# Final down-projection pair, last RMS norm and output store reworked into two token halves

A Trainium2 kernel in raw Bass, reviewed for correctness before it was run.

## The reference

~~~python
import math
import jax, jax.numpy as jnp
from jax import lax
import numpy as np
D_MODEL = 2048
BATCH = 1
SEQ = 512
DEPTH = 1
GRID_W = 64
HEAD_DIM = 128
MIX_WIDTH = D_MODEL
NA_WIDTH = MIX_WIDTH // 2
DA_WIDTH = MIX_WIDTH - NA_WIDTH
NA_HEADS = NA_WIDTH // HEAD_DIM
DA_HEADS = DA_WIDTH // HEAD_DIM
DA_QK_DIM = HEAD_DIM // 2
NA_WIN_ROWS_MAX = 8
NA_WIN_COLS = 16
T5_BUCKETS = 32
T5_MAX_DIST = 128
D_FF = -(-8 * D_MODEL // (3 * 256)) * 256
Q_BLOCK = 128
EPS = 1e-6
PROJ_WIDTH = 3 * NA_WIDTH + 2 * DA_HEADS * 2 * DA_QK_DIM + DA_WIDTH
kernel_name = "hybrid_na_diffattn_adaln_block"
def rms_norm(x, g):
    xf = x.astype(jnp.float32)
    y = xf * lax.rsqrt(jnp.mean(xf * xf, axis=-1, keepdims=True) + EPS)
    return (y * g.astype(jnp.float32)).astype(x.dtype)
def neighbourhood_attention(q, k, v, rpb):
    B, S, H, dh = q.shape
    rows = S // GRID_W
    kr = min(NA_WIN_ROWS_MAX, rows)
    kc = NA_WIN_COLS
    qg = q.reshape(B, rows, GRID_W, H, dh)
    kg = k.reshape(B, rows, GRID_W, H, dh)
    vg = v.reshape(B, rows, GRID_W, H, dh)
    r = jnp.arange(rows)
    row_start = jnp.clip(r - kr // 2, 0, rows - kr)
    key_rows = row_start[:, None] + jnp.arange(kr)[None, :]
    k_band = kg[:, key_rows]
    v_band = vg[:, key_rows]
    cidx = jnp.arange(GRID_W)
    col_start = jnp.clip(cidx - kc // 2, 0, GRID_W - kc)
    in_win = (cidx[None, :] >= col_start[:, None]) & (cidx[None, :] < col_start[:, None] + kc)
    rel_r = key_rows - r[:, None] + NA_WIN_ROWS_MAX - 1
    rel_c = jnp.clip(cidx[None, :] - cidx[:, None], -(kc - 1), kc - 1) + NA_WIN_COLS - 1
    bias = rpb.astype(jnp.float32)[:, rel_r[:, None, :, None], rel_c[None, :, None, :]]
    s = jnp.einsum('brqhd,brjkhd->bhrqjk', qg, k_band).astype(jnp.float32) * (dh ** -0.5)
    s = s + bias[None]
    s = jnp.where(in_win[:, None, :], s, -jnp.inf)
    p = jax.nn.softmax(s.reshape(B, H, rows, GRID_W, kr * GRID_W), axis=-1)
    p = p.reshape(B, H, rows, GRID_W, kr, GRID_W).astype(v.dtype)
    o = jnp.einsum('bhrqjk,brjkhd->brqhd', p, v_band)
    return o.reshape(B, S, H * dh)
def t5_bucket(rel):
    nb = T5_BUCKETS // 2
    ret = jnp.where(rel > 0, nb, 0)
    n = jnp.abs(rel)
    max_exact = nb // 2
    nf = jnp.maximum(n, 1).astype(jnp.float32)
    large = max_exact + (jnp.log(nf / max_exact) / math.log(T5_MAX_DIST / max_exact)
                         * (nb - max_exact)).astype(jnp.int32)
    large = jnp.minimum(large, nb - 1)
    return ret + jnp.where(n < max_exact, n, large)
def differential_attention(q, k, v, t5_table, lam):
    B, S, H, _, dq = q.shape
    nblk = S // Q_BLOCK
    kpos = jnp.arange(S)
    q_blocks = jnp.moveaxis(q.reshape(B, nblk, Q_BLOCK, H, 2, dq), 1, 0)
    starts = jnp.arange(nblk) * Q_BLOCK
    table = t5_table.astype(jnp.float32)
    scale = dq ** -0.5
    def block_fn(args):
        qb, start = args
        qpos = start + jnp.arange(Q_BLOCK)
        bias = jnp.transpose(table[t5_bucket(kpos[None, :] - qpos[:, None])], (2, 0, 1))
        s = jnp.einsum('bqhmd,bkhmd->bhmqk', qb, k).astype(jnp.float32) * scale
        s = s + bias[None, :, None]
        p = jax.nn.softmax(s, axis=-1)
        a = (p[:, :, 0] - lam * p[:, :, 1]).astype(v.dtype)
        return jnp.einsum('bhqk,bkhd->bqhd', a, v)
    o = lax.map(block_fn, (q_blocks, starts))
    return jnp.moveaxis(o, 0, 1).reshape(B, S, H, v.shape[-1])
def setup_inputs(seed: int = 0) -> dict:
    key = jax.random.key(seed)
    ks = jax.random.split(key, 20)
    f32 = jnp.float32
    D = D_MODEL
    nrm = lambda k, shape, s: jax.random.normal(k, shape, f32) * s
    return {
        "x": nrm(ks[0], (BATCH, SEQ, D), 1.0),
        "c": nrm(ks[1], (BATCH, D), 1.0),
        "w_ada": nrm(ks[2], (DEPTH, D, 6 * D), 0.5 * D ** -0.5),
        "b_ada": nrm(ks[3], (DEPTH, 6 * D), 0.01),
        "norm1_g": 1.0 + nrm(ks[4], (DEPTH, D), 0.02),
        "w_in": nrm(ks[5], (DEPTH, D, PROJ_WIDTH), D ** -0.5),
        "na_rpb": nrm(ks[6], (DEPTH, NA_HEADS, 2 * NA_WIN_ROWS_MAX - 1, 2 * NA_WIN_COLS - 1), 0.5),
        "na_out_g": 1.0 + nrm(ks[7], (DEPTH, NA_WIDTH), 0.02),
        "da_lambda": nrm(ks[8], (DEPTH, 4, DA_QK_DIM), 0.1),
        "da_subln_g": 1.0 + nrm(ks[9], (DEPTH, HEAD_DIM), 0.02),
        "t5_table": nrm(ks[10], (T5_BUCKETS, DA_HEADS), 0.5),
        "w_out": nrm(ks[11], (DEPTH, MIX_WIDTH, D), MIX_WIDTH ** -0.5),
        "norm2_g": 1.0 + nrm(ks[12], (DEPTH, D), 0.02),
        "w_gate": nrm(ks[13], (DEPTH, D, D_FF), D ** -0.5),
        "w_up": nrm(ks[14], (DEPTH, D, D_FF), D ** -0.5),
        "w_down": nrm(ks[15], (DEPTH, D_FF, D), D_FF ** -0.5),
        "final_g": 1.0 + nrm(ks[16], (D,), 0.02),
    }
def reference(x, c, w_ada, b_ada, norm1_g, w_in, na_rpb, na_out_g, da_lambda, da_subln_g,
              t5_table, w_out, norm2_g, w_gate, w_up, w_down, final_g):
    B, S, D = x.shape
    cs = jax.nn.silu(c)
    o1 = NA_WIDTH
    o2 = o1 + NA_WIDTH
    o3 = o2 + NA_WIDTH
    o4 = o3 + DA_HEADS * 2 * DA_QK_DIM
    o5 = o4 + DA_HEADS * 2 * DA_QK_DIM
    for layer in range(DEPTH):
        mod = cs @ w_ada[layer] + b_ada[layer]
        sh1, sc1, g1, sh2, sc2, g2 = jnp.split(mod, 6, axis=-1)
        h = rms_norm(x, norm1_g[layer]) * (1 + sc1[:, None]) + sh1[:, None]
        proj = h @ w_in[layer]
        na_q = proj[..., :o1].reshape(B, S, NA_HEADS, HEAD_DIM)
        na_k = proj[..., o1:o2].reshape(B, S, NA_HEADS, HEAD_DIM)
        na_v = proj[..., o2:o3].reshape(B, S, NA_HEADS, HEAD_DIM)
        da_q = proj[..., o3:o4].reshape(B, S, DA_HEADS, 2, DA_QK_DIM)
        da_k = proj[..., o4:o5].reshape(B, S, DA_HEADS, 2, DA_QK_DIM)
        da_v = proj[..., o5:].reshape(B, S, DA_HEADS, HEAD_DIM)
        na_o = rms_norm(neighbourhood_attention(na_q, na_k, na_v, na_rpb[layer]), na_out_g[layer])
        lam_init = 0.8 - 0.6 * math.exp(-0.3 * layer)
        lp = da_lambda[layer].astype(jnp.float32)
        lam = jnp.exp(jnp.sum(lp[0] * lp[1])) - jnp.exp(jnp.sum(lp[2] * lp[3])) + lam_init
        da_o = differential_attention(da_q, da_k, da_v, t5_table, lam)
        da_o = (rms_norm(da_o, da_subln_g[layer]) * (1.0 - lam_init)).reshape(B, S, DA_WIDTH)
        mix = jnp.concatenate([na_o, da_o], axis=-1) @ w_out[layer]
        x = x + g1[:, None] * mix
        h2 = rms_norm(x, norm2_g[layer]) * (1 + sc2[:, None]) + sh2[:, None]
        ff = (jax.nn.silu(h2 @ w_gate[layer]) * (h2 @ w_up[layer])) @ w_down[layer]
        x = x + g2[:, None] * ff
    return rms_norm(x, final_g)
_drawn_inputs = setup_inputs
def setup_inputs(seed=0):
    import zlib
    import numpy as np
    out = dict(_drawn_inputs(seed))
    spreads = {}
    factors = {'b_ada': 3.978,
     'norm1_g': 8.0,
     'na_out_g': 8.0,
     'da_lambda': 5.745,
     'da_subln_g': 8.0,
     't5_table': 2.825,
     'norm2_g': 8.0,
     'final_g': 2.906}
    for name, (base, spread) in spreads.items():
        noise = np.random.default_rng([zlib.crc32(name.encode()), seed]).standard_normal(out[name].shape)
        drawn = base * np.exp(spread * noise) if base else spread * noise
        out[name] = __import__('jax').numpy.asarray(drawn.astype(out[name].dtype))
    for name, factor in factors.items():
        out[name] = (out[name] * factor).astype(out[name].dtype)
    return out
~~~

## The kernel before

This version passed the check below.

Parts that the change does not touch are left out, as marked.

~~~python
import math
from contextlib import ExitStack
import numpy as np
import concourse.bass as bass
from concourse import mybir
from concourse.alu_op_type import AluOpType as ALU
F32 = mybir.dt.float32
F32R = mybir.dt.float32r
ACT = mybir.ActivationFunctionType
AX = mybir.AxisListType
P = 128
D = 2048
S = 512
KT = D // P
QB = S // P
NH = 16
NAH = 8
GW = 64
WIN = 16
RR, RC = 15, 31
GR = S // GW
TC = GW // QB
SUB = 8
SW = SUB * GR
NSUB = GW // SUB
NA_FROM = (5, 3, 1, 0)
NA_WIDTH = (3, 4, 4, 3)
NA_SKIP = (0, 0, 0, SW)
FF = 5632
FT = FF // P
CH = 4
FC = FT // CH
HALF = KT // 2
PW = HALF * P
PH = 7
HS = S // 2
NPL = 4
FS = FT - NPL
NF = 7
PLAIN0 = (0, FT - 2 * PH)
ST0 = 2 * PH
UPDATES = 3
EPS = 1e-6
LAM_INIT = 0.8 - 0.6 * math.exp(-0.3 * 0)
BIG = 1e30
LAG = 1
BW = 2 * (NAH - 1) * GW
RAW_A, RAW_B = 6, 4
FIRST = 2
KA, KB = 8, 6
ROWS = (2, 1, 1, 2, 1, 1, 2, 1, 1, 2, 1, 1)
NK = KA + KB
# ... lines 53 to 55 left out
AO = 8
ADA = {"na4": (6, -6), "da4": (4, 48 - 4 * (NAH + 1)), "da6": (4, 48 - 4 * (NAH + 1))}
ADA_O = 72
MIX_POOL = 12
# ... lines 60 to 62 left out
SHIFT = 4 * HALF
SD0 = DOWN0 + SHIFT
PD2 = SD0 + NF * HALF
PCOLS = PH * P
ORDER = ((0, 0), (0, 1), (1, 0), (1, 1))
BY_HALF = ((1, 0), (1, 1), (0, 0), (0, 1))
BY_TILE = ((0, 0), (1, 0), (0, 1), (1, 1))
RAW_OF = {(0, 0): 0, (0, 1): 2, (1, 0): 3, (1, 1): 1}
GRP0 = NH + KT // 2
PAD = 64
SPLIT_NO = {"A11": 0, "A22": 2, "S3": 3, "S2": 4, "S1": 5, "A12": 6, "S4": 8}
FORM_SLOT = {"A11": 0, "A22": 1, "S2": 0, "S3": 3, "S1": 4, "A12": 1, "S4": 3}
FIRST_SLOT = {"A11": 0, "A22": 4, "A12": 3, "S3": 1, "S2": 0, "S1": 4, "S4": 4}
FIRST_NO = {"A22": -1, "A12": 0, "A11": 3, "S3": 4, "S2": 5, "S1": 6, "S4": 8}
FORM_RAW = {"A11": 0, "A22": 3, "S2": 3, "S3": 0, "S1": 2, "A12": 1, "S4": 1}
# ... lines 78 to 82 left out
def layer(nc, x, c, w_ada, b_ada, norm1_g, w_first, w_in, rpb, na_g, lam_p, sub_g, t5, w_out, norm2_g, w_gu, w_down,
          final_g, out):
    ctx = ExitStack()
    with ctx:
        def sb(name, cols, dt=F32, parts=P):
            return ctx.enter_context(nc.sbuf_tensor(name, [parts, cols], dt))
        def sem(name):
            return ctx.enter_context(nc.semaphore(name))
        def bank(name):
            return ctx.enter_context(nc.psum_tensor(name, [P, S], F32))
        h_at = (nc.sbuf_base + 31) // 32 * 32
        H = sb("H", 2 * KT * S, F32R)
        H_hi, H_lo = H[:, 0:KT * S], H[:, KT * S:2 * KT * S]
        x_at = (nc.sbuf_base + 31) // 32 * 32
        X = sb("X", KT * S)
# ... lines 98 to 122 left out
        LINE = 128
# ... lines 124 to 130 left out
        TW = HALF * HS
# ... lines 132 to 149 left out
        PT = [[split_att[:, S * (2 * i + w):S * (2 * i + w + 1)] for w in range(2)] for i in range(2)]
# ... lines 151 to 163 left out
        rpb_d = nc.dram_tensor("rpb_d", [2 * PAD + NAH * RR * RC], F32, kind="Internal")
        t5_d = nc.dram_tensor("t5_d", [NAH, 1024], F32, kind="Internal")
        f_d = nc.dram_tensor("f_d", [FT, P, S], F32, kind="Internal")
        keys_d = nc.dram_tensor("keys_d", [NK, P, S], F32, kind="Internal")
        PS = ctx.enter_context(nc.psum_tensor("PS", [P, 2 * S], F32))
# ... lines 169 to 210 left out
        pool_sq, sq_added = sem("pool_sq"), sem("sq_added")
        na_scaled = sem("na_scaled")
        mix_hi, mix_ready, mix_ready_p = sem("mix_hi"), sem("mix_ready"), sem("mix_ready_p")
        x_new = sem("x_new")
        t_made, h2_hi = sem("t_made"), sem("h2_hi")
        mlp_ready = sem("mlp_ready")
        gated, f_made, f_hi = sem("gated"), sem("f_made"), sem("f_hi")
        t_step, t_hi, t_lo = sem("t_step"), sem("t_hi"), sem("t_lo")
        summed, p1_kept, b_kept, u_made = sem("summed"), sem("p1_kept"), sem("b_kept"), sem("u_made")
        c11_made, c12_made, c2_made, silu_made = sem("c11_made"), sem("c12_made"), sem("c2_made"), sem("silu_made")
        f_stored, f_ready = sem("f_stored"), sem("f_ready")
        early_in, f_in = [sem(f"early_in{i}") for i in range(2)], [sem(f"f_in{i}") for i in range(7)]
        e_in = [sem(f"e_in{i}") for i in range(2)]
        dve_passed, pool_passed = sem("dve_passed"), sem("pool_passed")
        y_made, y_out = sem("y_made"), sem("y_out")
        def blocks(ap):
            return ap.rearrange("p (q t) -> p q t", t=P)
        def w_parts(slot):
            if slot < 2:
                return W_hi[:, slot * PW:slot * PW + PW], W_lo[:, slot * PW:slot * PW + PW]
            return W2_hi[:, :], W2_lo[:, :]
        def form_parts(slot):
            if slot < 2:
                hi, lo = w_parts(slot)
                return hi.rearrange("p (k c) -> p k c", c=HS), lo.rearrange("p (k c) -> p k c", c=HS)
            c0 = (slot - 3) * 4 * S
            return [h[:, c0:c0 + 4 * S].rearrange("p (k c) -> p k c", c=S)[:, :, HS:S] for h in (H_hi, H_lo)]
        def raw_part(slot):
            return raw[:, slot * PW:slot * PW + PW]
        def raw_form(slot):
            return raw_part(slot).rearrange("p (k c) -> p k c", c=HS)
# ... lines 242 to 249 left out
        LAND = {"T2": T2, "T3": T3, "T4": T4, "H": (H_hi, H_lo, H_f), "T1": T1}
        IN_H = (("H", 4), ("H", 5), ("H", 6), ("H", 7))
        EARLY = (("T4", 0), ("T4", 1), ("T4", 2), ("T4", 3), ("T2", 0), ("T2", 1), ("T2", 2), ("T2", 3)) + IN_H\
            + (("T3", 0), ("T3", 1))
        LATE = tuple(("H", k) for k in (8, 9, 10, 11, 12, 13, 14, 0, 4, 5, 6, 7, 1, 2))
        LAST = (("T2", 0), ("T2", 1), ("T2", 2), ("T2", 3), ("T3", 0), ("T3", 1), ("T3", 2), ("T3", 3)) + IN_H\
            + (("T1", 0), ("T1", 1))
        HOMES = {"early": EARLY, "late": LATE, "last": LAST}
        ENDING = [(i, h, b) for h in (1, 0) for i in (HALF - 2, HALF - 1) for b in range(2)]
        def ending_no(n):
            return SD0 - 7 + n + 2 * (n >= 6)
        MOVED = tuple(j for j in range(2 * PH) if EARLY[j] != LATE[j])
        def f_home(where, j):
            name, k = where[j]
            return [a[:, k * S:k * S + S] for a in LAND[name]]
        RUNS = [("early", 0, 4), ("early", 4, 8), ("early", 8, 12), ("early", 12, 14),
# ... lines 266 to 271 left out
        def load_f(eng, r, n_used):
            kind, j0, j1 = RUNS[r]
            n = j1 - j0
            t0 = {"early": 0, "late": 0, "b1": ST0, "b2": ST0 + HALF, "last": PLAIN0[1]}[kind] + j0
            eng.wait_ge(used, n_used)
            eng.wait_ge(f_stored, 16 * (t0 + n))
            src = f_d.ap()[t0:t0 + n].rearrange("t p n -> p t n")
# ... lines 279 to 292 left out
        def b2_part(j):
            return [a[:, (HALF + j) * S:(HALF + j + 2) * S] for a in (H_hi, H_lo, H_f)]
        def down_no(c, i, q):
            return 4 * i + ((DOWN0, PD2)[c] + q)
        def plain_landed(slot, c, i):
            h = slot % 2
            k0, k2 = (1, 2)[h], (2, 1)[h]
            base = landings(slot, FT - 1 + GRP0)
            return 16 * k0 * i + (base + 16 * k0) if c == 0 else\
                 16 * k2 * i + (base + 16 * (k0 * HALF + HALF + k2))
        def form_landed(slot, f, shift):
            if not shift:
                return landings(slot, f + GRP0)
            return 16 * f + (landings(slot, FT - 1 + GRP0) + 16 * ((1, 2)[slot % 2] * HALF + 1 - FT))
        T_DONE = 6 * HALF
        def stage(u):
            e = (tail, gf)[u % 2]
            return e[:, 0:2 * S]
        def landings(slot, group):
            return 16 * group + 16 * (4, 4, 4, 4, 1 - NK, 1 - NK)[slot]
        SUM_PE = (5, 7, 9, 11, 13, 15)
        SUM_DVE = tuple(k for k in range(KT) if k not in SUM_PE)
        KEY_SLOTS = (0, 1, 4, 5)
        LATE_SLOTS = (2, 3, 0, 1)
        C_AFTER = (2, 3, 5, 9)
        def piece_no(p, w, each):
            return 4 * p + (HEAD0 + w) if each == 4 else 6 * p + w
        def pieces_of(p):
            return 4 if p < NK else 6
        PAIR1 = [(b, k) for k in range(HALF) for b in range(2)]
        PAIR2 = [(0, k) for k in range(HALF, HALF + LAG)]
# ... lines 324 to 326 left out
        PAIR_SRC = (0, 2, 1, 3)
        PAIR_MIX = [(0, 0), (0, 1), (1, 0), (1, 1)] + PAIR1[4:]
        def wait_before(eng, passed, what, value):
            eng.wait_ge(what, value)
            if not isinstance(value, int):
                eng.sem_inc(passed, 1)
        def backwards(ap):
            return blocks(ap)[:, :, ::-1]
        def q_tiles(ap, natural):
            if natural:
                return ap.rearrange("p (r c) -> p c r", r=GR)[:, ::-1, ::-1]
            return ap.rearrange("p (c r) -> p c r", r=GR)
        def key_subs(ap, natural):
            if natural:
                return ap.rearrange("p (r s c) -> p s r c", r=GR, s=NSUB)
# ... lines 342 to 361 left out
        def _(sp):
            def load(slot, src, cols):
                sp.dma_start(raw[:, slot * PW:slot * PW + cols], src).then_inc(raw_in[slot], 16)
            def load_head(p, w, each):
                piece = w + 2 * (each == 4 and w >= 2)
                if isinstance(p, int) and p < FIRST:
                    half, c0 = piece % 2, (3 * p + piece // 2) * P
                    sp.dma_start(blocks(raw[:, w * PW:w * PW + PW]),
                                 w_first[HALF * half:HALF * half + HALF, :, c0:c0 + P].rearrange("k p c -> p k c"))\
                        .then_inc(raw_in[w], 16)
                    return
                load(w, w_in[bass.ds(6 * p + (piece - 6 * FIRST), 1)].rearrange("a p n -> (a p) n"), PW)
            def load_key(p):
                sp.dma_start(key_land, keys_d.ap()[bass.ds(p, 1)].rearrange("a p n -> (a p) n")).then_inc(key_in, 16)
            def load_ada(half, u):
                sp.dma_start(adar[:, half * 1024:half * 1024 + 1024],
                             w_ada[bass.ds(64 + u, 1)].rearrange("a p n -> (a p) n")).then_inc(ada_in[half], 16)
            def load_mod(i):
                if i >= 4:
# ... lines 381 to 506 left out
            def load_tiles(slot, i, m0, t0, n):
                done = 0
                while done < n:
                    ch, k = divmod(t0 + done, FC)
                    some = min(n - done, FC - k)
                    sp.dma_start(raw[:, slot * PW + done * P:slot * PW + (done + some) * P],
                                 w_down[bass.ds((i + i if t0 == 0 else 2 * i) + (m0 + ch * KT), 1)].rearrange("a p n -> (a p) n")[:, k * P:(k + some) * P])\
                        .then_inc(raw_in[slot], 16)
                    done += some
            def load_plain(c, i, h, b):
# ... lines 517 to 529 left out
            for q in range(4):
                sp.wait_ge(lo_done, down_no(0, 0, q) + 1)
                load_plain(0, 1, *ORDER[q])
            with sp.Fori(2, HALF - 1) as i:
                for q in range(4):
                    sp.wait_ge(lo_done, down_no(0, i, q - 3))
                    load_plain(0, i, *BY_HALF[q])
            for n, (i, h, b) in enumerate(ENDING):
# ... lines 538 to 561 left out
            sp.wait_ge(lo_done, split_no(FT + HALF - 1, "S3", SHIFT))
            load_plain(1, 0, 0, 0)
            sp.wait_ge(lo_done, split_no(FT + HALF - 1, "S1", SHIFT))
            load_plain(1, 0, 0, 1)
            sp.wait_ge(summed, 4 * (FS + HALF))
            load_plain(1, 0, 1, 0)
            sp.wait_ge(lo_done, split_no(FT + HALF - 1, "S4", SHIFT))
            load_plain(1, 0, 1, 1)
            with sp.Fori(1, HALF - 1) as i:
                for q in range(4):
                    sp.wait_ge(lo_done, down_no(1, i, q - 3))
                    load_plain(1, i, *ORDER[q])
            for q in (0, 2, 1, 3):
                sp.wait_ge(lo_done, down_no(1, HALF - 2, 2 if q == 1 else q) + 1)
                load_plain(1, HALF - 1, *ORDER[q])
            for g in range(KT // 2):
                sp.wait_ge(y_made, 2 * g + 2)
                sp.dma_start(out[:, 2 * g * S:2 * (g + 1) * S], X[:, 2 * g * S:2 * (g + 1) * S]).then_inc(y_out, 16)
            sp.wait_ge(y_out, 16 * KT // 2)
        @block.tensor
        def _(pe):
            def tile(bank, w, j, src_hi, src_lo, k, start, stop):
                wh, wl = w[0][:, j * P:j * P + P], w[1][:, j * P:j * P + P]
                xh, xl = src_hi[:, k * S:k * S + S], src_lo[:, k * S:k * S + S]
                pe.matmul(bank[:, :], wh, xh, start=start, stop=False)
                pe.matmul(bank[:, :], wh, xl, start=False, stop=False)
                return pe.matmul(bank[:, :], wl, xh, start=False, stop=stop)
            def piece(n, slot, bank, src_hi, src_lo, kts, last_k, between=()):
                pe.wait_ge(lo_done, n + 1)
                for j, k in enumerate(kts):
                    if j in between:
                        between[j]()
                    mm = tile(bank, w_parts(slot), j, src_hi, src_lo, k, k == 0, k == last_k)
                mm.then_inc(used, 1)
            def pair(n, banks, ready, between1=(), between2=(), order1=PAIR1):
                for order, slots, n1, between in ((order1, (0, 2), n, between1), (PAIR2, (1, 2), n + 2, between2)):
                    seen = set()
                    for i, (b, k) in enumerate(order):
# ... lines 600 to 607 left out
                        if k % HALF == HALF - 1:
                            mm.then_inc(used, 1)
            def half_kts(h):
                return range(HALF * h, HALF * h + HALF)
            def scores(a, kind, q):
# ... lines 613 to 625 left out
                pe.matmul(out, qh[:, cols], kl[:, keys], start=False, stop=False)
                pe.matmul(out, ql[:, cols], kh[:, keys], start=False, stop=True).then_inc(scored, 1)
            def da_scores(a, t0, q):
                qh, ql, kh, kl = q_hi, q_lo, k_hi, k_lo
# ... lines 630 to 636 left out
                for m in range(2):
# ... lines 638 to 640 left out
                    pe.matmul(out, qh[r, cols], kl[r, :], start=False, stop=False)
                    pe.matmul(out, ql[r, cols], kh[r, :], start=False, stop=True).then_inc(scored, 1)
            def turn_v(a, kind):
                pe.wait_ge(v_out, a + 1)
# ... lines 645 to 869 left out
            with pe.Fori(NPL + 1, FT) as f:
                product_set(f)
            def down_pair(c, i, banks, banks_free, where, order=ORDER, f_wait=None):
                for q, (h, b) in enumerate(order):
                    opens, closes = (h, b) not in order[2:], (h, b) in order[2:]
                    if order == BY_TILE:
                        opens, closes = h == 0, h == 1
                    if opens:
                        banks_free(b)
                    pe.wait_ge(lo_done, down_no(c, i, q) + 1)
                    wh, wl = w_parts(q % 2)
                    for j in range(PH):
                        if f_wait and b == 0:
                            pe.wait_ge(f_ready, ready_no(f_wait, PH * h + j))
                        hi, lo = wh[:, j * P:j * P + P], wl[:, j * P:j * P + P]
                        xh, xl, _ = f_home(where, PH * h + j)
                        pe.matmul(banks[b][:, :], hi, xh, start=opens and j == 0, stop=False)
                        pe.matmul(banks[b][:, :], hi, xl, start=False, stop=False)
                        mm = pe.matmul(banks[b][:, :], lo, xh, start=False, stop=closes and j == PH - 1)
                    mm.then_inc(used, 1)
            OM = (Ob, Mb)
            def added(i, count):
                return lambda b: pe.wait_ge(x_new, 2 * i + (count - 3 + b))
            down_pair(0, 0, OM, lambda b: pe.wait_ge(u_made, 4 * FS - 3), EARLY, f_wait="early")
            down_pair(0, 1, Tb, lambda b: pe.wait_ge(u_made, 4 * FS - 3), EARLY, BY_HALF)
            pe.wait_ge(f_ready, 2 * PH + len(MOVED))
            with pe.Fori(1, HALF // 2 - 1) as j:
                down_pair(0, 2 * j, OM, added(2 * j, KT), LATE, BY_HALF)
                down_pair(0, 2 * j + 1, Tb, added(2 * j + 1, KT), LATE, BY_HALF)
            for n, (i, h, b) in enumerate(ENDING):
# ... lines 900 to 903 left out
                for j in range(PH):
# ... lines 905 to 908 left out
                    mm = pe.matmul(bank[:, :], lo, xh, start=False, stop=h == 0 and j == PH - 1, skip_group_check=True)
                mm.then_inc(used, 1)
            def down_set(f, first=False):
                pe.wait_ge(c11_made, nth(f) - 1)
# ... lines 913 to 920 left out
                if first:
                    pe.wait_ge(x_new, 2 * KT - 1)
                form(f, "S2", Tb[0], T2c, shift=SHIFT, first=first)
                pe.wait_ge(u_made, 4 * f - 4 * NPL)
                form(f, "S3", Sb[1], T3c, shift=SHIFT, first=first)
                pe.wait_ge(c12_made, 2 * f - 2 * NPL)
                form(f, "S1", Sb[0], T1c, reopen=True, shift=SHIFT, first=first)
                pe.wait_ge(p1_kept, nth(f))
                form(f, "A12", Pb[0], B21, start=False, reopen=True, low_first=True, shift=SHIFT, first=first,
                     ready=ready_no("b2", 6) if first else None)
                pe.wait_ge(c2_made, 2 * f - (2 * NPL - 2))
                form(f, "S4", Sb[0], B22, start=False, reopen=True, shift=SHIFT, first=first)
            down_set(FT, True)
            with pe.Fori(FT + 1, FT + HALF) as f:
                down_set(f)
            down_pair(1, 0, OM, lambda b: pe.wait_ge(x_new, 2 * KT + 2 * HALF - 2), LAST, f_wait="last")
            down_pair(1, 1, Tb, lambda b: pe.wait_ge(x_new, 3 * KT), LAST)
            with pe.Fori(1, HALF // 2 - 1) as j:
                down_pair(1, 2 * j, OM, added(2 * j, 3 * KT), LAST)
                down_pair(1, 2 * j + 1, Tb, added(2 * j + 1, 3 * KT), LAST)
            down_pair(1, HALF - 2, OM, added(HALF - 2, 3 * KT), LAST)
            down_pair(1, HALF - 1, Tb, added(HALF - 1, 3 * KT), LAST, BY_TILE)
            token_sum(2)
        @block.scalar
        def _(act):
            def split(n, slot, raw_slot, count, cols=PW, slot_free=2):
                act.wait_ge(raw_in[raw_slot], count)
                if slot_free:
                    act.wait_ge(used, n + (1 - slot_free))
                act.activation(w_parts(slot)[0][:, 0:cols], raw[:, raw_slot * PW:raw_slot * PW + cols],
                               ACT.Copy).then_inc(hi_done, 1)
            def split_head(p, w, each):
                split(piece_no(p, w, each), w % 2, w, landings(w, p))
            def exp(a, kind, q):
                maps = 1 if kind == "na" else 2
                for m in range(maps):
                    t = q * maps + m
                    act.wait_ge(biased, score_no(a, kind) + (t + 1))
                    e = na_scores(q) if kind == "na" else E0[q] if m == 0 else E1[q % 2]
                    act.activation(e, e, ACT.Exp, bias=nmax[:, t:t + 1], scale=-1.0, accum_out=rs[:, t:t + 1])\
                        .then_inc(exped, 1)
            def take_out(p, w, each, views, what, scale):
                act.wait_ge(used, piece_no(p, w, each) + 1)
                act.activation(*views, ACT.Copy, scale=scale).then_inc(what, 1)
            def take_q(p, each, kind):
                take_out(p, 1, each, q_views(kind, q_hi, Pb[0][:, :]), q_high, -q_scale(kind))
            def take_v4(p, kind):
                if kind == "na":
                    last = NSUB - 1
                    dst, src = key_subs(vT, False), key_subs(Pb[1][:, :], True)
                    act.wait_ge(used, piece_no(p, 3, 4) + 1)
                    act.activation(dst[:, 0], src[:, last], ACT.Copy).then_inc(v_part, 1)
                    take_out(p, 3, 4, (dst[:, 1:NSUB], src[:, 0:last]), v_out, 1.0)
                else:
                    take_out(p, 3, 4, (vT, Pb[1][:, :]), v_out, 1.0)
            def take_turned_na(a, g):
                act.wait_ge(turned, 4 * a + 2 * g + 2)
                if not isinstance(a, int) or a > 0:
                    act.wait_ge(weighed, 4 * a)
                act.activation(PN_hi[:, g * S:g * S + S], Tb[g][:, :], ACT.Copy).then_inc(t_high, 2)
            def take_turned(a, k):
                act.wait_ge(turned, 4 * a + (k + 1))
                if k >= 2 or not isinstance(a, int) or a > 0:
                    act.wait_ge(weighed, 4 * a + (k - 1))
                act.activation(PT[k % 2][0], Tb[k % 2][:, :], ACT.Copy).then_inc(t_high, 1)
            def take_v_high(a):
                act.wait_ge(v_turned, a + 1)
                act.activation(V_hi, Mb[:, :], ACT.Copy).then_inc(v_high, 1)
            def o_square(a):
                act.wait_ge(weighed, 4 * a + 4)
                act.activation(sq[:, 0:S], Ob[:, :], ACT.Square).then_inc(o_sq, 1)
            def inverse_root(width, log_sem, n, done):
                act.activation(root[:, :], Mb[:, :], ACT.Ln, bias=eps[:, 0:1], scale=1.0 / width).then_inc(log_sem, 1)
                act.wait_ge(log_sem, n)
                act.activation(rstd[:, :], root[:, :], ACT.Exp, scale=-0.5).then_inc(done, 1)
            def o_rooted(a):
                act.wait_ge(o_sum, a - (NAH - 1))
                inverse_root(P, o_log, a - (NAH - 1), o_rstd)
            def all_root(n, width):
                act.wait_ge(stat_made, n - 1) if n > 1 else act.wait_ge(sq_summed, len(SUM_PE) + 1)
                inverse_root(width, log_made, n, root_made)
            def token_root(n):
                act.wait_ge(x_new, KT if n == 3 else KT * (UPDATES + 1))
                act.activation(sq[:, 0:S], X[:, (KT - 1) * S:], ACT.Square).then_inc(last_sq, 1)
                if n == 3:
                    split_out(KT // 2, 2, 1, 3)
                act.wait_ge(stat_made, n - 1)
                inverse_root(D, log_made, n, root_made)
            def take_key(p):
                act.wait_ge(key_in, 16 * p + 16)
                act.activation(k_hi, key_land, ACT.Copy).then_inc(k_high, 1)
            def na_step4(p, pkind, a):
                split_head(p, 1, 4)
# ... lines 1014 to 1291 left out
            def t_high_down(u):
                for i, t in enumerate((T1, T3, T2, T4)):
                    act.wait_ge(t_step, T_DONE + 4 * u + 1 + i)
                    act.activation(t[0][:, u * HS:u * HS + HS], t[2][:, u * HS:u * HS + HS], ACT.Copy).then_inc(t_hi, 1)
            def split_ending(n):
                i, h, b = ENDING[n]
# ... lines 1298 to 1332 left out
            def keep_p1_down(f):
                act.wait_ge(used, form_no(f, 1, SHIFT))
                act.wait_ge(c12_made, 2 * f - 2 * NPL)
                act.activation(p1s, Pb[0][:, 0:S], ACT.Copy).then_inc(p1_kept, 1)
            def down_set(f, last=False):
                split_form(f, "S3", summed, 4 * f + (1 - 4 * NPL), form_no(f, 0, SHIFT))
# ... lines 1339 to 1357 left out
                split_loaded(f + 1, "A11", SD0 + 3, SHIFT)
                b2_high(6)
                split_form(f, "S4", summed, 4 * f + (4 - 4 * NPL), SD0 + 5, FIRST_SLOT)
                split_loaded(f + 1, "A22", SD0 + 4, SHIFT)
            first_set(FT)
            with act.Fori(FT + 1, FT + HALF - 1) as f:
                down_set(f)
            down_set(FT + HALF - 1, last=True)
            f_high("last", 0, 1, 2, 3)
            split_down(1, 0, 1, slot_free=3)
            f_high("last", 4, 5, 6, 7)
            split_down(1, 0, 2)
            f_high("last", 8, 9, 10, 11, 12, 13)
            split_down(1, 0, 3)
            split_down(1, 1, 0)
            with act.Fori(1, HALF - 1) as i:
                for q in range(1, 4):
                    split_down(1, i, q)
                split_down(1, i + 1, 0)
            for q in range(1, 4):
                split_down(1, HALF - 1, q, BY_TILE)
            act.activation(root_warm[:, :], eps[:, :], ACT.Ln)
            token_root(4)
        @block.vector
        def _(dve):
            def split(n, slot, raw_slot, cols=PW):
                dve.wait_ge(hi_done, n + 1)
                hi, lo = w_parts(slot)
                dve.tensor_tensor(lo[:, 0:cols], raw[:, raw_slot * PW:raw_slot * PW + cols], hi[:, 0:cols].bitcast(F32),
                                  ALU.subtract).then_inc(lo_done, 1)
            def split_head(p, w, each):
                split(piece_no(p, w, each), w % 2, w)
            def dot(wt, acc, count_sem):
                half = acc % 2
                dve.tensor_tensor_reduce(wt, wt, csb[:, half * 1024:half * 1024 + 1024], 1.0, 0.0, ALU.mult, ALU.add,
                                         st[:, acc:acc + 1]).then_inc(count_sem, 1)
            def ada(p, form, v):
                u, _ = ada_of(p, form)
# ... lines 1396 to 1423 left out
            def normalise(a, kind, q):
                t0 = score_no(a, kind)
                if kind == "na":
# ... lines 1427 to 1430 left out
                    e = na_scores(q)
                    dve.tensor_scalar(e, e, rr[:, q:q + 1], None, ALU.mult).then_inc(probs, 1)
                    return
                dve.wait_ge(exped, t0 + (2 * q + 2))
# ... lines 1435 to 1446 left out
            def take_v(a):
                dve.wait_ge(v_high, a + 1)
                dve.tensor_tensor(V_lo, Mb[:, :], V_hi.bitcast(F32), ALU.subtract).then_inc(v_ready, 1)
            def turned_low(a, k):
                dve.wait_ge(t_high, 4 * a + (k + 1))
                hi, lo = PT[k % 2]
                dve.tensor_tensor(lo, Tb[k % 2][:, :], hi.bitcast(F32), ALU.subtract).then_inc(turned_out, 1)
            def turned_low_na(a, g):
                dve.wait_ge(t_high, 4 * a + 2 * g + 2)
                at = slice(g * S, g * S + S)
                dve.tensor_tensor(PN_lo[:, at], Tb[g][:, :], PN_hi[:, at].bitcast(F32), ALU.subtract).then_inc(turned_out, 2)
            def q_low(a, bank, kind):
                dve.wait_ge(q_high, a + 1)
                if kind == "na":
                    lo, q, hi = q_tiles(q_lo[:, :], False), q_tiles(bank[:, :], True), q_tiles(q_hi.bitcast(F32), False)
                else:
                    lo, q, hi = blocks(q_lo[:, :]), backwards(bank[:, :]), blocks(q_hi.bitcast(F32))
                dve.scalar_tensor_tensor(lo, q, -q_scale(kind), hi, ALU.mult, ALU.subtract).then_inc(q_out, 1)
            def k_low(a, src):
                dve.wait_ge(k_high, a + 1)
# ... lines 1467 to 2154 left out
            split_down(1, 0, 3)
            def rest(i, banks):
                split_down(1, i + 1, 0)
                for b in range(2):
                    update_x(2 * i + b, banks[b], 5 * KT, down_no(1, i, 2 + b) + 1)
            def plain_pair(i, banks):
                for q in range(1, 4):
                    split_down(1, i, q)
                rest(i, banks)
            rest(0, (Ob, Mb))
            plain_pair(1, Tb)
            with dve.Fori(1, HALF // 2 - 1) as j:
                plain_pair(2 * j, (Ob, Mb))
                plain_pair(2 * j + 1, Tb)
            plain_pair(HALF - 2, (Ob, Mb))
            split_down(1, HALF - 1, 1, BY_TILE)
            split_down(1, HALF - 1, 2, BY_TILE)
            add_down(1, HALF - 1, 0, BY_TILE)
            split_down(1, HALF - 1, 3, BY_TILE)
            add_down(1, HALF - 1, 1, BY_TILE)
            token_rstd(4)
            for k in range(KT):
                xk = X[:, k * S:k * S + S]
                dve.scalar_tensor_tensor(xk, xk, gfin[:, k:k + 1], rstd[:, :], ALU.mult, ALU.mult).then_inc(y_made, 1)
        @block.gpsimd
        def _(pool):
            small = raw[0:NAH, 2 * PW:3 * PW]
            rpb_rows = raw[0:NAH, 3 * PW:3 * PW + RR * RC]
            t5_cols = raw[0:NAH, 3 * PW + S:3 * PW + S + 32]
            zeros = raw[0:1, 3 * PW + S + 32:3 * PW + S + 32 + PAD]
            pool.dma_start(rpb_rows, rpb).then_inc(tab_in, 16)
            pool.dma_start(t5_cols, t5).then_inc(tab_in, 16)
            pool.memset(small[0:NAH, :], 0.0).then_inc(tab_ready, 1)
            pool.memset(zeros, 0.0).then_inc(tab_ready, 1)
            pool.memset(ident[:, :], 0.0).then_inc(id_ready, 1)
            pool.memset(sqacc[:, :], 0.0).then_inc(acc_zero, 1)
            pool.wait_ge(tab_in, 32)
            pool.tensor_scalar(rpb_rows, rpb_rows, -1.0, None, ALU.mult).then_inc(tab_ready, 1)
            pool.tensor_scalar(t5_cols, t5_cols, -1.0, None, ALU.mult).then_inc(tab_ready, 1)
            pool.wait_ge(tab_ready, 4)
            starts = bucket_starts()
            for t in range(16):
                lo, hi = starts[t], starts[t + 1]
                behind = small[0:NAH, S - hi:S - lo]
                pool.tensor_scalar(behind, behind, t5_cols[:, t:t + 1], None, ALU.add).then_inc(tab_ready, 1)
                if t:
                    ahead = small[0:NAH, S - 1 + lo:S - 1 + hi]
                    pool.tensor_scalar(ahead, ahead, t5_cols[:, 16 + t:17 + t], None, ALU.add).then_inc(tab_ready, 1)
            pool.wait_ge(tab_ready, 35)
            pool.dma_start(t5_d.ap(), small[0:NAH, 0:1024]).then_inc(tab_out, 16)
            flat = rpb_d.ap()
            pool.dma_start(flat[PAD:PAD + NAH * RR * RC].rearrange("(h n) -> h n", h=NAH), rpb_rows).then_inc(tab_out, 16)
# ... lines 2207 to 2230 left out
            def da_bias(a):
                src = bass.AP(t5_d, 0, [[1024, NAH], [1, P], [1, BW]])
                pool.dma_start(bias, src[bass.ds(a - NAH, 1)].rearrange("a p u -> (a p) u")).then_inc(bias_in, 16)
            def add_square(k, n):
                xk = X[:, bass.ds(k * S, S)]
                pool.tensor_tensor(sq[:, S:2 * S], xk, xk, ALU.mult).then_inc(pool_sq, 1)
                pool.wait_ge(pool_sq, n + 1)
                pool.tensor_tensor(sqacc[:, :], sqacc[:, :], sq[:, S:2 * S], ALU.add).then_inc(sq_added, 1)
                pool.wait_ge(sq_added, n + 1)
            pool.wait_ge(id_ready, 2)
            pool.wait_ge(acc_zero, 1)
            for e in range(NK):
                pool.wait_ge(key_out, e + 1)
                pool.dma_start(keys_d.ap()[e], key_stage[e % 4]).then_inc(key_stored[e % 4], 16)
            na_bias_mask(0)
            with pool.Fori(1, NAH) as a:
# ... lines 2247 to 2256 left out
            pool.wait_ge(stat_made, 1)
            pool.memset(sqacc[:, :], 0.0).then_inc(acc_zero, 1)
            for k in range(MIX_POOL):
                pool.wait_ge(mix_hi, k + 1)
                pool.tensor_tensor(H_lo[:, k * S:k * S + S], X[:, k * S:k * S + S], H_hi[:, k * S:k * S + S].bitcast(F32),
                                   ALU.subtract).then_inc(mix_ready_p, 1)
            for g in range(4):
                pool.wait_ge(mix_ready_p, 4 * g + 4) if g < MIX_POOL // 4 else \
# ... lines 2265 to 2267 left out
            with pool.Fori(0, KT - 1) as m:
                pool.wait_ge(x_new, m + 1)
                add_square(m, m + NAH)
            def store_f(f):
                pool.wait_ge(f_made, f + 1)
                pool.dma_start(f_d.ap()[bass.ds(f, 1)].rearrange("a p n -> (a p) n"), ftile).then_inc(f_stored, 16)
            def load_stage(u):
                if u >= 2:
# ... lines 2276 to 2284 left out
            store_f(FT - 1)
            load_f(pool, 7, DOWN0)
            pool.wait_ge(x_new, KT + 1)
            pool.wait_ge(f_stored, 16 * FT)
            for u in range(HALF):
                load_stage(u)
            for r in (8, 9):
                load_f(pool, r, SD0 - 4)
            for r in range(10, 14):
                load_f(pool, r, SD0)
            for r, n in enumerate((PD2 - 4, PD2 - 3, PD2 - 2, PD2 - 2)):
                load_f(pool, 14 + r, n)
            pool.wait_ge(x_new, 3 * KT + 1)
            pool.memset(sqacc[:, :], 0.0).then_inc(acc_zero, 1)
            pool.wait_ge(acc_zero, 3)
            with pool.Fori(0, KT - 1) as m:
                pool.wait_ge(x_new, m + (UPDATES * KT + 1))
                add_square(m, m + (NAH + KT - 1))
def kernel(x, c, w_ada, b_ada, norm1_g, w_in, na_rpb, na_out_g, da_lambda, da_subln_g, t5_table, w_out, norm2_g,
           w_gate, w_up, w_down, final_g):
    import concourse.bacc as bacc
    from concourse.bass_utils import run_bass_kernel_spmd
    def columns(v):
        return np.asarray(v).reshape(-1, P).T
    def pieces(w, blocks):
        return np.asarray(w).reshape(2, HALF, P, blocks, P).transpose(3, 0, 2, 1, 4).reshape(2 * blocks, P, PW)
    wi = np.asarray(w_in[0]).reshape(D, 2, 3, NAH, P).transpose(0, 1, 3, 2, 4).reshape(D, 3 * D)
    n_first = 3 * FIRST * P
    gu = np.stack([pieces(w_gate[0], FT).reshape(FT, 2, P, PW), pieces(w_up[0], FT).reshape(FT, 2, P, PW)], axis=1)
    arrays = {
        "x": np.asarray(x)[0].T.reshape(KT, P, S).transpose(1, 0, 2).reshape(P, KT * S),
# ... lines 2316 to 2333 left out
    for name, a in arrays.items():
        a = np.ascontiguousarray(a)
        ins["in_" + name] = a
        args.append(nc.dram_tensor("in_" + name, a.shape, mybir.dt.from_np(a.dtype), kind="ExternalInput").ap())
    args.append(nc.dram_tensor("out_0", (P, KT * S), F32, kind="ExternalOutput").ap())
# ... lines 2339 to 2343 left out
~~~

## The change

The tail of the kernel is shortened by computing the last two output tiles one 256-token half at a time. The norm, scaling and store of the first half can then overlap the matmuls of the second. All four weight pieces of the last pair stay resident, two in `W` and two in H tiles that are no longer needed. The scalar engine applies `final_g` to the first 14 tiles ahead of time, so the vector engine only multiplies batches of tiles by a broadcast `rstd` half.

~~~diff
--- before.py
+++ after.py
@@ -222,8 +222,10 @@
         early_in, f_in = [sem(f"early_in{i}") for i in range(2)], [sem(f"f_in{i}") for i in range(7)]
         e_in = [sem(f"e_in{i}") for i in range(2)]
         dve_passed, pool_passed = sem("dve_passed"), sem("pool_passed")
         y_made, y_out = sem("y_made"), sem("y_out")
+        half_new, half_sq, half_added = sem("half_new"), sem("half_sq"), sem("half_added")
+        half_sum, half_log, half_root, gained = sem("half_sum"), sem("half_log"), sem("half_root"), sem("gained")
         def blocks(ap):
             return ap.rearrange("p (q t) -> p q t", t=P)
         def w_parts(slot):
             if slot < 2:
@@ -304,8 +306,21 @@
             if not shift:
                 return landings(slot, f + GRP0)
             return 16 * f + (landings(slot, FT - 1 + GRP0) + 16 * ((1, 2)[slot % 2] * HALF + 1 - FT))
         T_DONE = 6 * HALF
+        DONE = KT - 2
+        BATCHES = (((0, 7), (7, DONE), (DONE, KT)), ((DONE, KT), (0, 5), (5, 10), (10, DONE)))
+        def last_parts(q):
+            if q < 2:
+                return w_parts(q)
+            c0 = (HALF + 2 * (q - 2)) * S
+            return [h[:, c0:c0 + PW] for h in (H_hi, H_lo)]
+        def token_half(k, h, n=1):
+            return X[:, k * S:(k + n) * S].rearrange("p (t n) -> p t n", n=S)[:, :, h * HS:h * HS + HS]
+        def half_cols(ap, h):
+            return ap[:, h * HS:h * HS + HS]
+        half_squares = [[half_cols(sq[:, 0:S], b) for b in range(2)], [gate_a, gate_b]]
+        half_banks = (Pb[0], Sb[1])
         def stage(u):
             e = (tail, gf)[u % 2]
             return e[:, 0:2 * S]
         def landings(slot, group):
@@ -573,12 +588,17 @@
                     load_plain(1, i, *ORDER[q])
             for q in (0, 2, 1, 3):
                 sp.wait_ge(lo_done, down_no(1, HALF - 2, 2 if q == 1 else q) + 1)
                 load_plain(1, HALF - 1, *ORDER[q])
-            for g in range(KT // 2):
-                sp.wait_ge(y_made, 2 * g + 2)
-                sp.dma_start(out[:, 2 * g * S:2 * (g + 1) * S], X[:, 2 * g * S:2 * (g + 1) * S]).then_inc(y_out, 16)
-            sp.wait_ge(y_out, 16 * KT // 2)
+            n_made = n_out = 0
+            for h in range(2):
+                for k0, k1 in BATCHES[h]:
+                    n_made += 2 if k0 == DONE else 1
+                    n_out += 1
+                    sp.wait_ge(y_made, n_made)
+                    to = out[:, k0 * S:k1 * S].rearrange("p (t n) -> p t n", n=S)[:, :, h * HS:h * HS + HS]
+                    sp.dma_start(to, token_half(k0, h, k1 - k0)).then_inc(y_out, 16)
+            sp.wait_ge(y_out, 16 * n_out)
         @block.tensor
         def _(pe):
             def tile(bank, w, j, src_hi, src_lo, k, start, stop):
                 wh, wl = w[0][:, j * P:j * P + P], w[1][:, j * P:j * P + P]
@@ -938,10 +958,38 @@
             with pe.Fori(1, HALF // 2 - 1) as j:
                 down_pair(1, 2 * j, OM, added(2 * j, 3 * KT), LAST)
                 down_pair(1, 2 * j + 1, Tb, added(2 * j + 1, 3 * KT), LAST)
             down_pair(1, HALF - 2, OM, added(HALF - 2, 3 * KT), LAST)
-            down_pair(1, HALF - 1, Tb, added(HALF - 1, 3 * KT), LAST, BY_TILE)
-            token_sum(2)
+            def sum_first_half():
+                pe.wait_ge(half_added, 2)
+                pe.matmul(half_cols(half_banks[0], 0), ones[:, :], half_cols(sqacc, 0), start=True, stop=True)\
+                    .then_inc(half_sum, 1)
+            for h in range(2):
+                for b in range(2):
+                    if h == 0:
+                        pe.wait_ge(x_new, 3 * KT + 2 * (HALF - 2) + b - 1)
+                    out_half = half_cols((Tb, (Ob, Mb))[h][b], h)
+                    for kh in range(2):
+                        q = 2 * b + kh
+                        if h == 0:
+                            pe.wait_ge(lo_done, down_no(1, HALF - 1, q) + 1)
+                        elif b == 0:
+                            pe.wait_ge(x_new, 3 * KT + DONE)
+                        wh, wl = last_parts(q)
+                        for j in range(PH):
+                            if (h, b, kh, j) == (1, 0, 1, 0):
+                                sum_first_half()
+                            hi, lo = wh[:, j * P:j * P + P], wl[:, j * P:j * P + P]
+                            xh, xl = [half_cols(x, h) for x in f_home(LAST, PH * kh + j)[0:2]]
+                            pe.matmul(out_half, hi, xh, start=kh == 0 and j == 0, stop=False)
+                            pe.matmul(out_half, hi, xl, start=False, stop=False)
+                            mm = pe.matmul(out_half, lo, xh, start=False, stop=kh == 1 and j == PH - 1)
+                    mm.then_inc(used, 1)
+            pe.wait_ge(half_added, 3)
+            pe.matmul(half_cols(half_banks[1], 1), ones[:, :], half_cols(sqacc, 1), start=True, stop=False)
+            pe.wait_ge(half_sq, 4)
+            pe.matmul(half_cols(half_banks[1], 1), ones[:, :], half_squares[1][1], start=False, stop=True)\
+                .then_inc(half_sum, 1)
         @block.scalar
         def _(act):
             def split(n, slot, raw_slot, count, cols=PW, slot_free=2):
                 act.wait_ge(raw_in[raw_slot], count)
@@ -1369,16 +1417,41 @@
             split_down(1, 0, 2)
             f_high("last", 8, 9, 10, 11, 12, 13)
             split_down(1, 0, 3)
             split_down(1, 1, 0)
-            with act.Fori(1, HALF - 1) as i:
+            act.preload_act_table_set("natural_log_exp_and_others")
+            def with_gain(k):
+                act.wait_ge(sq_added, k + (NAH + KT))
+                xk = X[:, bass.ds(k * S, S)]
+                act.activation(xk, xk, ACT.Copy, scale=gfin[:, bass.ds(k, 1)]).then_inc(gained, 1)
+            def split_last(q):
+                slot = RAW_OF[BY_TILE[q]]
+                act.wait_ge(raw_in[slot], plain_landed(slot, 1, HALF - 1))
+                act.wait_ge(used, down_no(1, HALF - 2, 3 if q == 1 else 2) + 1)
+                act.activation(last_parts(q)[0][:, 0:PCOLS], raw[:, slot * PW:slot * PW + PCOLS], ACT.Copy)\
+                    .then_inc(hi_done, 1)
+            for q in range(1, 4):
+                split_down(1, 1, q)
+            split_down(1, 2, 0)
+            with act.Fori(2, HALF - 1) as i:
                 for q in range(1, 4):
                     split_down(1, i, q)
+                with_gain(2 * i - 4)
+                with_gain(2 * i - 3)
                 split_down(1, i + 1, 0)
             for q in range(1, 4):
-                split_down(1, HALF - 1, q, BY_TILE)
-            act.activation(root_warm[:, :], eps[:, :], ACT.Ln)
-            token_root(4)
+                split_last(q)
+            for k in range(2 * HALF - 6, DONE):
+                with_gain(k)
+            for h in range(2):
+                for b in range(2):
+                    act.wait_ge(half_new, 2 * h + b + 1)
+                    act.activation(half_squares[h][b], token_half(DONE + b, h)[:, 0], ACT.Square).then_inc(half_sq, 1)
+                act.wait_ge(half_sum, h + 1)
+                act.activation(half_cols(root, h), half_cols(half_banks[h], h), ACT.Ln, bias=eps[:, 0:1], scale=1.0 / D)\
+                    .then_inc(half_log, 1)
+                act.wait_ge(half_log, h + 1)
+                act.activation(half_cols(rstd, h), half_cols(root, h), ACT.Exp, scale=-0.5).then_inc(half_root, 1)
         @block.vector
         def _(dve):
             def split(n, slot, raw_slot, cols=PW):
                 dve.wait_ge(hi_done, n + 1)
@@ -2166,17 +2239,54 @@
             with dve.Fori(1, HALF // 2 - 1) as j:
                 plain_pair(2 * j, (Ob, Mb))
                 plain_pair(2 * j + 1, Tb)
             plain_pair(HALF - 2, (Ob, Mb))
-            split_down(1, HALF - 1, 1, BY_TILE)
-            split_down(1, HALF - 1, 2, BY_TILE)
-            add_down(1, HALF - 1, 0, BY_TILE)
-            split_down(1, HALF - 1, 3, BY_TILE)
-            add_down(1, HALF - 1, 1, BY_TILE)
-            token_rstd(4)
-            for k in range(KT):
-                xk = X[:, k * S:k * S + S]
-                dve.scalar_tensor_tensor(xk, xk, gfin[:, k:k + 1], rstd[:, :], ALU.mult, ALU.mult).then_inc(y_made, 1)
+            def split_last(q):
+                dve.wait_ge(hi_done, down_no(1, HALF - 1, q) + 1)
+                hi, lo = last_parts(q)
+                slot = RAW_OF[BY_TILE[q]]
+                dve.tensor_tensor(lo[:, 0:PCOLS], raw[:, slot * PW:slot * PW + PCOLS], hi[:, 0:PCOLS].bitcast(F32),
+                                  ALU.subtract).then_inc(lo_done, 1)
+            def update_half(h, b):
+                dve.wait_ge(used, down_no(1, HALF - 1, 2 * h + b) + 1)
+                xh = token_half(DONE + b, h)[:, 0]
+                dve.scalar_tensor_tensor(xh, half_cols((Tb, (Ob, Mb))[h][b], h), mod[:, 5 * KT + DONE + b:5 * KT + DONE + b + 1],
+                                         xh, ALU.mult, ALU.add).then_inc(half_new, 1)
+            def add_half(h, b):
+                dve.wait_ge(half_sq, 2 * h + b + 1)
+                if h + b:
+                    dve.wait_ge(half_added, 2 * h + b)
+                else:
+                    dve.wait_ge(sq_added, NAH + KT - 1 + DONE)
+                acc = half_cols(sqacc, h)
+                dve.tensor_tensor(acc, acc, half_squares[h][b], ALU.add).then_inc(half_added, 1)
+            def scale_batch(h, k0, k1):
+                xs = token_half(k0, h, k1 - k0)
+                dve.tensor_tensor(xs, xs, half_cols(rstd, h).unsqueeze(1).broadcast_to([P, k1 - k0, HS]), ALU.mult)\
+                    .then_inc(y_made, 1)
+            def scale_last(h):
+                for b in range(2):
+                    xh = token_half(DONE + b, h)[:, 0]
+                    dve.scalar_tensor_tensor(xh, xh, gfin[:, DONE + b:DONE + b + 1], half_cols(rstd, h), ALU.mult, ALU.mult)\
+                        .then_inc(y_made, 1)
+            for q in range(1, 4):
+                split_last(q)
+            update_half(0, 0)
+            update_half(0, 1)
+            add_half(0, 0)
+            add_half(0, 1)
+            dve.wait_ge(half_root, 1)
+            dve.wait_ge(gained, DONE)
+            scale_batch(0, *BATCHES[0][0])
+            update_half(1, 0)
+            scale_batch(0, *BATCHES[0][1])
+            add_half(1, 0)
+            scale_last(0)
+            update_half(1, 1)
+            dve.wait_ge(half_root, 2)
+            scale_last(1)
+            for k0, k1 in BATCHES[1][1:]:
+                scale_batch(1, k0, k1)
         @block.gpsimd
         def _(pool):
             small = raw[0:NAH, 2 * PW:3 * PW]
             rpb_rows = raw[0:NAH, 3 * PW:3 * PW + RR * RC]
@@ -2296,9 +2406,9 @@
                 load_f(pool, 14 + r, n)
             pool.wait_ge(x_new, 3 * KT + 1)
             pool.memset(sqacc[:, :], 0.0).then_inc(acc_zero, 1)
             pool.wait_ge(acc_zero, 3)
-            with pool.Fori(0, KT - 1) as m:
+            with pool.Fori(0, DONE) as m:
                 pool.wait_ge(x_new, m + (UPDATES * KT + 1))
                 add_square(m, m + (NAH + KT - 1))
 def kernel(x, c, w_ada, b_ada, norm1_g, w_in, na_rpb, na_out_g, da_lambda, da_subln_g, t5_table, w_out, norm2_g,
            w_gate, w_up, w_down, final_g):
~~~

## The check

The check is the build for the chip, then a run in the instruction-level simulator with its race detector on. The run must end, and the outputs must be finite and agree with the reference within bounds. The ways it can end:

A. it passes
B. a data race: two accesses to the same memory (SBUF, PSUM or DRAM) that nothing orders, a PSUM bank conflict among them
C. a semaphore race: a wait that different increments can meet, or an increment or clear that is not ordered with a wait and can change what the wait sees
D. deadlock or hang: instructions wait on each other for ever, whether the build finds the cycle, the simulator stops, or the run times out
E. NaN or inf turns up in an output or on the way
F. wrong values: finite, but they differ from the reference by more than the check allows
G. a read of memory that was never written or still holds another tile's data, or an access out of bounds
H. the build refuses the kernel: no space, an operand or instruction that the hardware rules do not allow, or a check of the builder such as low-precision accumulation
I. the chip stops the program with an error

## The review, before the run

**Weights of the last pair.** `last_parts(2)` and `last_parts(3)` are H columns 4096:5120 and 5120:6144, tiles 8 to 11. `LAST` keeps f only in H tiles 4 to 7, T1, T2 and T3. Tiles 8 to 15 held B2, whose last PE reads precede pair 0. `split_last` waits for `used` at pair 6, so the overwrite is ordered. Slot 1 waits for `down_no(1, 6, 3) + 1`, its last use. `BY_TILE[2b+kh]` is `(kh, b)`, matching `f_home(LAST, PH * kh + j)`. `hi_done` and `lo_done` keep order q = 0..3.

**`used`.** There are four increments in both versions, now one per `(h, b)`. `down_no(1, HALF-1, 2*h+b) + 1` matches.

**PSUM.** Half 0 goes to Tb after `x_new` 59+b, when tiles 10 and 11 have been drained. Half 1 goes to Ob and Mb after 62, when tiles 12 and 13 have been drained. The sums use Pb[0] and Sb[1], idle since the Strassen sets. The PSUM page of the Trainium skill says a starting matmul clears bits over its whole bank. Every group open at once here has its own bank, including the sum issued inside Ob's group. DVE or ACT reads one bank while PE writes another.

**Squares.** Before the last loop `sq_added` is 8+15 = 23, so tile k is done at k+24. That is `with_gain`'s wait, so the in-place gain follows the pool's read. The loop now has 14 trips and ends at 37, which is `NAH + KT - 1 + DONE`. It needs `x_new` up to 62, exactly what pairs 0 to 6 give. Half 0 sums 14 tiles plus 14 and 15. Half 1 adds tile 14 into `sqacc` and tile 15 by a second matmul.

**Gain count.** i = 2..6 covers k = 0..9 and the tail covers 10..13, so `gained` reaches 14. At trip i ACT needs tiles of pair i-2, whose DVE updates need nothing later from ACT. No cycle arises.

**Tail order.** The first-half chain is:
- `half_new` 1, 2
- `half_sq` 1, 2
- `half_added` 2
- `half_sum` 1
- `half_root` 1

DVE asks for none of PE's half-1 results before supplying `half_added` 2. For half 1, `half_new` 3 gives `half_sq` 3 and `half_added` 3. `half_new` 4 then gives `half_sq` 4, `half_sum` 2 and `half_root` 2. Each new semaphore has one incrementing engine.

**In-place X.** `scale_last(0)` follows the wait on `half_sq` 2, and `scale_last(1)` follows `half_root` 2, so the squares read unscaled data. `root` and `rstd` halves are disjoint. `half_log` orders Ln before Exp, and `half_added` orders successive DVE additions.

**Stores.** `y_made` runs 1, 2, 4, 6, 7, 8, 9 in both SP and DVE order. Seven DMAs give 112, as waited. A store of one token half may overlap DVE writes of the other, but the bytes are disjoint.

**Numerics.** (x·g)·rstd keeps the old multiplication order, and the split products are unchanged. The ScalarE page gives the activation an affine scale from a per-partition pointer, which `scale=gfin[:, bass.ds(k, 1)]` uses. `gfin` now has an ACT reader. The chain DVE, `x_new`, pool, `sq_added` orders it if DVE waited for the load early, as it probably does.

**Least trust.** `gate_a` and `gate_b` in `half_squares`: their declarations are not shown. They must be [P, 256], must not overlay `rstd` or live weights, and `gate_b` must have a dtype that can be multiplied with `ones`. The names fit the two token halves of the gate product, dead by now. A mismatch would be refused at build; an overlay on `rstd` would race with `scale_batch`. The table preload call and the register-held scale pointer are smaller build risks.

Chances: A 74%, B 7%, C 2%, D 3%, E 1%, F 3%, G 2%, H 7%, I 1%.

Forecast: A

## The result

The version passed the check.

## An earlier try

An earlier version of this change failed with a data race:

~~~text
RaceCondition: Single-core race (core 0)
WRITE(W_hi) without proper synchronization with prior op READ(W_hi) which is PE instruction #10840, but this WRITE is only synchronized with PE instructions through #10838.
Prior Instruction I-5485 :  PE Matmult out=[dt.float32@M_set:[[512, 128], [1, 512]]] in=[dt.float32r@T3_55_set+3584:[[4096, 128], [1, 512]], dt.float32r@W_hi_set+1024:[[2048, 128], [1, 128]]] start_tensor_calc=False stop_tensor_calc=False tile_size=(128, 128) tile_position=(0, 0) 
Current Instruction I-7347 : ACT Activation wait:S[used]>=539 out=[dt.float32r@W_hi_set+1024:[[2048, 128], [1, 896]]] in=[dt.float32@raw_set+3072:[[6144, 128], [1, 896]], 0, 1, 0] func=ActivationFunctionType.Copy  update:S[hi_done]++1
~~~

From that version to this one:

~~~diff
--- before.py
+++ after.py
@@ -1420,19 +1420,19 @@
             split_down(1, 1, 0)
             act.preload_act_table_set("natural_log_exp_and_others")
             def with_gain(k):
                 act.wait_ge(sq_added, k + (NAH + KT))
                 xk = X[:, bass.ds(k * S, S)]
                 act.activation(xk, xk, ACT.Copy, scale=gfin[:, bass.ds(k, 1)]).then_inc(gained, 1)
             def split_last(q):
                 slot = RAW_OF[BY_TILE[q]]
                 act.wait_ge(raw_in[slot], plain_landed(slot, 1, HALF - 1))
-                act.wait_ge(used, down_no(1, HALF - 2, 3 if q == 1 else 2))
+                act.wait_ge(used, down_no(1, HALF - 2, 3 if q == 1 else 2) + 1)
                 act.activation(last_parts(q)[0][:, 0:PCOLS], raw[:, slot * PW:slot * PW + PCOLS], ACT.Copy)\
                     .then_inc(hi_done, 1)
             for q in range(1, 4):
                 split_down(1, 1, q)
             split_down(1, 2, 0)
             with act.Fori(2, HALF - 1) as i:
                 for q in range(1, 4):
                     split_down(1, i, q)
                 with_gain(2 * i - 4)
~~~

## Which parts matter

Each of these was run through the same check:

- the change without its part at lines 942 to 943 (from `down_pair(1, HALF - 1, Tb, added(HALF - 1, 3 * KT), LAST, BY_TILE)`) of the kernel before: failed with a data race ("PsumBankConflict: PSUM bank conflict (core 0): DVE READ(T0) and the earlier PE WRITE(T0) both use PSUM bank 4, partitions 0-31, and nothing orders them: the earlier instruction is PE instruction #10882 and engine DVE is only synchronized with PE instructions through #10880. Two engines may not access one 2048-byte PSUM bank within the same 32-partition quadrant at the same time, reads included and whether or not their bytes overlap (here partitions 0-127 on PE and 0-127 on DVE): the bank is one single-ported RAM per partition and the hardware does not ar")
- the change without its part at lines 1373 to 1380 (from `with act.Fori(1, HALF - 1) as i:`) of the kernel before: deadlocked ("DeadlockException: Deadlock detected! / simulate(): machine quiescent with 50 timeline(s) still parked — deadlock: /   core 0 I-10253: parked on DeviceAcquire { device: Engine { engine: Activation, component: WAIT_STAGE }, role: OTHER, parts: DeviceParts { mask: 65535, mode: 0 } }")
- the change without its part at lines 2170 to 2300 (from `split_down(1, HALF - 1, 1, BY_TILE)`) of the kernel before: failed with a data race ("RaceCondition: Single-core race (core 0) / WRITE(W_lo) without proper synchronization with prior op READ(W_lo) which is PE instruction #10862, but this WRITE is only synchronized with PE instructions through #10859. / Prior Instruction I-5509 :  PE Matmult out=[dt.float32@T0_set:[[512, 128], [1, 256]]] in=[dt.float32r@T2_53_set:[[4096, 128], [1, 256]], dt.float32r@W_lo_set:[[2048, 128], [1, 128]]] start_tensor_calc=False stop_tensor_calc=False tile_size=(128, 128) tile_position=(0, 0) ")

## Why

**Slot reuse in W.** `split_last(1)` refills slot 1, whose last reader is piece q = 3 of pair 6. The wait is `act.wait_ge(used, down_no(1, HALF - 2, 3 if q == 1 else 2) + 1)`.

The earlier try lacked the `+ 1`. Its report shows `wait:S[used]>=539`, which makes `down_no(1, 6, 3)` equal 539, so piece 3 ends at 540. A value of 539 covers only piece 2, which ends at PE #10838. Piece 3 starts at #10839, and its second matmul, #10840, is the read that raced. It reads `W_hi` at 1024 against T3, as `LAST[7]` and j = 0 predict.

**All four pieces stay resident.** Both halves read the same weights, so q = 2 and q = 3 may not go back into W. `last_parts` puts them in H tiles 8 to 11, which `LAST` does not use.

With the old vector tail kept (that part, lines 2170 to 2300, also holds the old pool loop), the run failed on a write to `W_lo` against PE #10862. That is the third matmul of the last pair, the first to read slot 0's low part. The likely writer is the old `split_down(1, HALF - 1, 2, BY_TILE)`; the printed report ends before naming it.

**What one `used` increment means.** A piece is 7 × 3 = 21 matmuls. The old loop raised `used` after each piece. The new loop raises it after each `(h, b)`, which is two pieces. The total is four in both.

With the old PE part kept, `update_half(0, 0)` was released after #10880, the end of one piece. It met #10882, which still wrote T0 in the second half of the contraction. Equal totals did not help; the place of `mm.then_inc(used, 1)` does.

**PSUM banks.** Half 0 goes to Tb and half 1 to `(Ob, Mb)`. The vector engine can therefore drain Tb[0] while PE works elsewhere. Putting half 1 in Tb as well would leave a drain of one half unordered with a write to the other half of the same bank (not run). The first writes wait for `x_new` 59 + b, and half 1 waits for 62, when those banks have been drained. The sums use `Pb[0]` and `Sb[1]`.

**Tail order.** PE stops inside `(1, 0)` at `pe.wait_ge(half_added, 2)`. On the vector engine both `add_half(0, b)` calls stand before `update_half(1, 0)`, which waits for the end of `(1, 0)`. Swapping them would close a cycle (not run).

With the old scalar part kept, the run deadlocked; the message shows one of 50 parked timelines, waiting to acquire Activation's wait stage. The message does not name the semaphore. One reading is that the old split of q = 3 waits for `used` 542. PE can raise that only after its own wait for q = 3's low part, which that split must precede. Later in the old scalar code, `token_root(4)` would also wait for `x_new` 64, while the new updates of the last two tiles raise `half_new` and leave `x_new` at 62.

**Gain in place.** `with_gain(k)` waits for `sq_added` at k + 24, the value after the pool has read and added tile k. One less would allow scaling before that square was ordered (not run). `gained` reaches 10 in the loop and 14 after it, matching `dve.wait_ge(gained, DONE)`.

**Stores.** `y_made` goes 1, 2, 4, 6, 7, 8, 9 in the order of `BATCHES` on both engines.

**Not settled.** No run shows whether the `used` wait is needed for q = 2 and 3, how much time is saved, or how narrow the numeric margin is. The declarations of `gate_a` and `gate_b` are left out; the pass is the evidence that they fit.

## On a chip

The change places `act.preload_act_table_set("natural_log_exp_and_others")` ahead of Copy, Square, Ln and Exp. The Trainium skill's page "ScalarE: Activation LUTs" says that a function missing from the active set gives a wrong result without a fault, that a compiler pass normally prevents this by placing the loads, and that the table fits are not fp32-exact. Whether the simulator models either is not shown, so the norm's values deserve a comparison on a chip.

## The review in hindsight

The forecast was right. The step that counted most was "Slot 1 waits for `down_no(1, 6, 3) + 1`, its last use": the earlier try failed exactly without that `+ 1`. The bank and tail-order walks, with `x_new` 59+b and 62 and `half_added` 2, also hold.

One argument was right but brief. "There are four increments in both versions, now one per `(h, b)`" gives the grouping beside the equal total, and the total alone would not have been enough. The run that kept the old PE part also had four increments and still raced. What makes it safe is that each increment comes after both `kh` pieces of a bank, which the review's "one per `(h, b)`" implies without working it out against 21 and 42 matmuls.

The review gave its least trust to `gate_a` and `gate_b`, whose declarations are left out. The failures whose messages name a tensor point instead to the `used` counts and the residence of the weights.

## What to carry to other kernels

When a loop is regrouped, check what each semaphore increment now certifies, not only that the total is unchanged: here four increments before and four after still raced when only one engine kept the old grouping. For a buffer slot that is refilled, find the last reader and compare the wait with the count after that reader; one too few is a race unless something else orders the refill. When data is read in a second pass, check that no writer still treats its slot as free after the first. An order change that spans engines has to land on all of them together.
